# A change to a kernel

A Trainium2 kernel in raw Bass. Each change is traced through the code before it is run; then its result is given, and at the end why.

## The inputs

From the reference program:

~~~python
D_MODEL = 1024
BATCH = 1
SEQ = 128
DEPTH = 2
DEC_BATCH = 1
DEC_SEQ = 256
PAST_LEN = 128
GRID_W = 64
N_MIXERS = 2
N_HYENA_LAYERS = (DEPTH + 1) // 2
N_ATTN_LAYERS = DEPTH // 2
SHORT_CONV = 3
FILTER_HIDDEN = 64
N_BANDS = 16
POS_EMB_DIM = 1 + 2 * N_BANDS
DECAY_TARGET = 1e-2
FAST_DECAY_PCT = 0.3
SLOW_DECAY_PCT = 1.5
N_HEADS = 16
HEAD_DIM = D_MODEL // N_HEADS
WIN_ROWS = 8
WIN_COLS = 16
Q_BLOCK = 128
N_GROUPS = 4
EXPERTS_PER_GROUP = 4
N_EXPERTS = N_GROUPS * EXPERTS_PER_GROUP
TOP_K = 2
D_EXPERT = 512
DEEPNORM_ALPHA = (2 * DEPTH) ** 0.25
DEEPNORM_BETA = (8 * DEPTH) ** -0.25
LN_EPS = 1e-5
kernel_name = 'hybrid_hyena_natten_hmoe_diffusion_step'
~~~

The reference program's inputs, by name, type and shape:

~~~text
x_prompt: float32 [1, 128, 1024]
x_sample: float32 [1, 256, 1024]
cache_k: float32 [1, 1, 16, 128, 64]
cache_v: float32 [1, 1, 16, 128, 64]
c: float32 [1, 1024]
c_ctx: float32 [1024]
w_ada: float32 [2, 1024, 6144]
b_ada: float32 [2, 6144]
ln_g: float32 [2, 2, 1024]
ln_b: float32 [2, 2, 1024]
hy_w_in: float32 [1, 1024, 3072]
hy_b_in: float32 [1, 3072]
hy_conv_w: float32 [1, 3, 3072]
hy_conv_b: float32 [1, 3072]
hy_f_w1: float32 [1, 33, 64]
hy_f_b1: float32 [1, 64]
hy_f_w2: float32 [1, 64, 64]
hy_f_b2: float32 [1, 64]
hy_f_w3: float32 [1, 64, 2048]
hy_f_freq: float32 [1, 64]
hy_decay: float32 [1, 2048]
hy_d: float32 [1, 1024]
hy_w_out: float32 [1, 1024, 1024]
hy_b_out: float32 [1, 1024]
na_w_qkv: float32 [1, 1024, 3072]
na_b_qkv: float32 [1, 3072]
na_rpb: float32 [1, 16, 15, 31]
na_w_out: float32 [1, 1024, 1024]
na_b_out: float32 [1, 1024]
moe_w_group: float32 [2, 1024, 4]
moe_b_group: float32 [2, 4]
moe_w_expert: float32 [2, 1024, 16]
moe_b_expert: float32 [2, 16]
moe_w_up: float32 [2, 16, 1024, 1024]
moe_w_down: float32 [2, 16, 512, 1024]
~~~

## The kernel

This version passes the check below. Parts that the changes do not touch are left out, as marked.

~~~python
import math
from contextlib import ExitStack
import numpy as np
import concourse.bass as bass
from concourse import mybir
D = 1024
KT = D // 128
PROMPT, SAMPLE = 128, 256
TOK = PROMPT + SAMPLE
TT = TOK // 128
COND = [0, 1, 1]
DEPTH = 2
# ... lines 13 to 15 left out
PAIRS = HEADS // 2
# ... lines 17 to 24 left out
PAD = TOK + 3
# ... lines 26 to 28 left out
RING = 6
EXTRA = 5
ADA_W, IN_W, OUT_W, QKV_W = 12, 6, 2, 6
MOE_W = 3 * EXPERTS
COND_SEG = [("cond0", 0, 0, 1), ("cond1", 0, 1, 1), ("cond2", 0, 2, 2), ("cond3", 0, 11, 1),
            ("cond4", 1, 0, 1), ("cond5", 1, 1, 1), ("cond6", 1, 2, 1), ("cond7", 1, 3, 1)]
DOTS = [[4, 5, 6, 7, 8, 9, 10], [4, 5, 6, 7, 8, 9, 10, 11]]
DOT_ROWS = [4 * len(pieces) for pieces in DOTS]
# ... lines 37 to 42 left out
W_AT, W_SLOT, W_COUNT, W_PREV = {}, [], [], []
def place_weights():
    free, held, last, loads = list(range(RING)), [], {}, {}
    for name in LOAD_ORDER:
        n = PIECES.get(name, 1)
        W_AT[name] = len(W_SLOT)
# ... lines 49 to 66 left out
def ending(l):
    return [(f"out{l}_00", 1), (f"out{l}_01", 1), (f"out{l}_10", 1), (f"xf{l}_0", 2), (f"out{l}_11", 1), (f"logit{l}_0", 1), (f"tok{l}_0", 2),
            (f"out{l}_20", 1), (f"xf{l}_1", 2), (f"out{l}_21", 1), (f"logit{l}_1", 1), (f"tok{l}_1", 2),
            (f"gf{l}", 1), (f"xf{l}_2", 2), (f"logit{l}_2", 1), (f"tok{l}_2", 2), (f"rank{l}", 1)]
G_AT = {}
# ... lines 72 to 81 stand in the diff
def bank_of(g):
    shift = 0
    for first, fixed, bank in (("out0_00", "xf0_2", 4), ("xm1_0", "xm1_0", 0), ("out1_00", "xf1_2", 4)):
        if g >= G_AT[first]:
            shift = bank - G_AT[fixed] % 8
    return (g + shift) % 8
def ada_row(n):
    return 0 if n == 0 else 2 * n - 1
def ada_col(n, count):
    return min(2 * n + 2, 2 * count - 1)
V_ADA, V_CC, V_CS, V_BQK = 0, 96, 104, 112
V_BIN, V_CW, V_CB = 128, 152, 224
V_LNG, V_LNB = 248, 280
V_COLS = 312
# ... lines 96 to 160 left out
def build(nc, A, y_prompt, y_sample, new_k, new_v):
# ... lines 162 to 164 left out
    AX = mybir.AxisListType.X
    ctx = ExitStack()
    with ctx:
        origin = (nc.sbuf_base + 31) // 32 * 32
        def at(name, shape, offset, dt=f32):
            return nc.alloc_sbuf_tensor_at(name, shape, dt, offset=origin + offset)
        RA = RING * 16384
# ... lines 172 to 174 left out
        RM = RK + 24576
        RS = RM + 15872
# ... lines 177 to 181 left out
        uT = at("uT", [128, KT, PAD], RA + 12288)
# ... lines 183 to 194 left out
        x0T = at("x0T", [128, KT, PAD], RX0)
        dabs = at("dabs", [128, 2 * D], RX0)
        ones = at("ones", [1, 128], RS + 12288)
        mh2 = at("mh2", [128, TOK], RX0 + 8192)
        qT = at("qT", [128, KT, TOK], RX0)
        tok = at("tok", [128, TT, D], RTOK)
        fw3 = at("fw3", [128, D], RTOK)
# ... lines 202 to 207 stand in the diff
        rows = at("rows", [128, 2, D], RK)
        row_beta = at("row_beta", [128, D], RA + 12288)
        rows_moe = at("rows_moe", [128, 3, D], RK + 8192)
        PT = at("PT", [128, 2, 2, 384], RK)
# ... lines 212 to 215 left out
        P = at("P", [128, 3, 2, 384], RM + 4096)
# ... lines 217 to 246 left out
        ohT = at("ohT", [128, TT, 128], RM + 10496)
# ... lines 248 to 253 left out
        arow_at = [at("arow0", [128, 2, 512], RS + 12288 + 4096), at("arow1", [128, 2, 512], RS + 12288)]
# ... lines 255 to 260 left out
        yg = at("yg", [128, 2, 256], o + 6144)
        skip = at("skip", [128, D], o); o += 8192
        first = at("first", [128, V_COLS + 136], o); o += 4 * V_COLS + 544
        VT, ident, cols = first[:, 0:V_COLS], first[:, V_COLS:V_COLS + 128], first[:, V_COLS + 128:V_COLS + 136]
        mod = [at(f"mod{l}", [128, 48, 2], o + 384 * l) for l in range(2)]; o += 768
        scond = at("scond", [128, KT, 32], o); o += 1024
        cond_sum = at("cond_sum", [128, 2], o); o += 32
# ... lines 268 to 274 left out
        ps = [ctx.enter_context(nc.psum_tensor(f"bank{i}", [128, 512], f32)) for i in range(8)]
        def sem(name):
            return ctx.enter_context(nc.semaphore(name))
        w_loaded = [sem(f"w_loaded{r}") for r in range(RING + EXTRA)]
        expert_done = [sem(f"expert_done{l}") for l in range(DEPTH)]
        group_ready = sem("group_ready")
        evacuated = [sem(f"evacuated{b}") for b in range(8)]
        first_in, x_in, filt_in, rows_in, rows_moe_in, moe_in, att_in, dft_in = (
            sem(n) for n in ("first_in", "x_in", "filt_in", "rows_in", "rows_moe_in", "moe_in", "att_in", "dft_in"))
        scond_ready, mod_ready, scond_zero = sem("scond_ready"), sem("mod_ready"), sem("scond_zero")
        cond_sum_ready = sem("cond_sum_ready")
        sb_ready, dot_done = sem("sb_ready"), sem("dot_done")
        ones_ready, in0_half, row_ready = sem("ones_ready"), sem("in0_half"), sem("row_ready")
# ... lines 288 to 293 stand in the diff
        guards_ready, z_ready, z_used, u_ready, Y_ready = (
            sem(n) for n in ("guards_ready", "z_ready", "z_used", "u_ready", "Y_ready"))
        var_ready, sd_ready, mean_ready, norm_done, ln_done, dve_step = (
            sem(n) for n in ("var_ready", "sd_ready", "mean_ready", "norm_done", "ln_done", "dve_step"))
        ex_ready, ex_done, M_ready, nb_ready, idx_ready = (
            sem(n) for n in ("ex_ready", "ex_done", "M_ready", "nb_ready", "idx_ready"))
        s_ready, max_ready, p_ready, rden_ready, t_ready, pv_done, o_evac, bias_in, pad_ready = (
            sem(n) for n in ("s_ready", "max_ready", "p_ready", "rden_ready", "t_ready", "pv_done", "o_evac",
                             "bias_in", "pad_ready"))
        pt_ready = [sem(f"pt_ready{i}") for i in range(2)]
        scaled = [sem(f"scaled{i}") for i in range(2)]
        bias_in = [sem(f"bias_in{i}") for i in range(3)]
        kv_out = sem("kv_out")
        spread_ready, spread_evac, wk_ready, acc_ready, eye_ready, eps_ready = (
            sem(n) for n in ("spread_ready", "spread_evac", "wk_ready", "acc_ready", "eye_ready", "eps_ready"))
        y_out = sem("y_out")
        slots_cleared = [sem(f"slots_cleared{l}") for l in range(DEPTH)]
        slots = [nc.dram_tensor(f"slots{l}", [(MAX_BLOCKS + 4) * SLOT_TOK, D], f32).ap() for l in range(DEPTH)]
        moe_sems = []
        for l in range(DEPTH):
            moe_sems.append({n: sem(f"{n}{l}") for n in (
                "oh_pair", "oh_moved", "oh_ready", "gathered", "xgs_ready", "idx_i_ready", "slots_filled", "x_added", "rows0_in", "rows1_in", "xgT_ready", "up_ready", "sa_ready",
                "he_ready", "heT_ready", "y_ready", "ysb_ready", "yg_ready", "ohk_ready", "ohT_ready", "srow_ready", "combined")})
# ... lines 317 to 327 stand in the diff
        def cond_rows(l):
            return ring[W_SLOT[W_AT[f"sb{l}"]]]
        def wait_weights(eng, i):
            eng.wait_ge(w_loaded[W_SLOT[i]], 16 * W_COUNT[i])
        def wait_group(eng, g):
            eng.wait_ge(group_ready, g + 1)
        def wait_evacuated(eng, g):
            eng.wait_ge(evacuated[g % 8], g // 8 + 1)
        def wait_all_evacuated(eng, end):
            for g in range(end - 8, end):
                wait_evacuated(eng, g)
        @block.sync
        def _(sp):
# ... lines 341 to 353 left out
            def wait_slot_free(i):
# ... lines 355 to 369 left out
                sp.wait_ge(group_ready, last_group(j) + 1)
# ... lines 371 to 381 left out
            def experts(l):
# ... lines 383 to 395 left out
                for i in range(MOE_W):
# ... lines 397 to 403 left out
                    elif i == RING and l == 0:
                        for j in range(KT):
                            wait_evacuated(sp, G_AT["inv"] + j)
                    elif i == RING or i == RING + 1:
                        sp.wait_ge(group_ready, G_AT[f"out{l}_21"] + 1)
                        if l == 1:
                            sp.wait_ge(kv_out, 32)
                    elif i == RING + 2:
                        sp.wait_ge(group_ready, G_AT[f"tok{l}_2"] + 2)
# ... lines 413 to 425 left out
            def cond(k):
                seg, l, n0, count = COND_SEG[k]
                for n in range(count):
                    load(W_AT[seg] + n, A["w_ada"][l][:, (n0 + n) * 512:(n0 + n + 1) * 512], 8)
            def load_named(name):
                kind, _, n = name.partition("_")
# ... lines 432 to 489 left out
        def _(pool):
# ... lines 491 to 499 left out
            nc.gpsimd.memset(zt[:], 0.0).then_inc(guards_ready, 1)
            nc.gpsimd.memset(acc[:], 0.0).then_inc(guards_ready, 1)
# ... lines 502 to 504 left out
            pool.wait_ge(group_ready, G_AT["in_0"] + 4)
# ... lines 506 to 513 left out
            def load_rows(l, bias):
                row_to_all(rows[:, 0, :], bias, D).then_inc(rows_in, 16)
# ... lines 516 to 518 left out
            def moe_side(l):
# ... lines 520 to 526 left out
                nc.gpsimd.memset(yg[:], 0.0).then_inc(S["yg_ready"], 2)
                nc.gpsimd.memset(ohT[:], 0.0).then_inc(S["ohT_ready"], 1)
                for t in range(TT):
                    for h in range(2):
                        wait_evacuated(pool, G_AT[f"tok{l}_{t}"] + h)
# ... lines 532 to 539 left out
                pool.wait_ge(evacuated[G_AT[f"gf{l}"] % 8], G_AT[f"gf{l}"] // 8 + 1)
                total = whole_pairs(pool.value_load(NBi[0:1, 32:33], min_val=EXPERTS, max_val=MAX_BLOCKS))
                with pool.Fori(0, total - 1) as g:
                    pool.wait_ge(S["ysb_ready"], g + 1)
                    for c in range(2):
                        nc.gpsimd.tensor_tensor(yg[:, c, :], ysb[:], gate_s[:, c, :], ALU.mult).then_inc(S["yg_ready"], 1)
            pool.wait_ge(Y_ready, 3)
            load_rows(0, A["hy_b_out"])
            pool.wait_ge(group_ready, G_AT["inv"] + KT)
# ... lines 549 to 569 left out
        def _(pe):
            def bank(g):
                if g >= 8:
                    wait_evacuated(pe, g - 8)
                return ps[bank_of(g)]
            def mm(out, lhsT, rhs, first=True, last=True):
                return nc.tensor.matmul(out, lhsT, rhs, start=first, stop=last)
            def cond(name, l, n0, count):
                for n in range(count + 1):
                    if n < count:
                        i = W_AT[name] + n
                        out = bank(G_AT[name] + ada_row(n))
                        wait_weights(pe, i)
                        w = w_view(i, 8, 512)
                        for k in range(KT):
                            q = slice(32 * (k % 4), 32 * (k % 4) + 32)
                            last = mm(out[q, :], scond[:, k, :], w[:, k, :], k < 4, k >= 4)
                        last.then_inc(group_ready, 1)
                    if n >= 1:
                        out = bank(G_AT[name] + ada_col(n - 1, count))
                        wait_evacuated(pe, G_AT[name] + ada_row(n - 1))
                        for f in range(4):
# ... lines 592 to 597 stand in the diff
                        g = G_AT[name] + 2 * (c - conds[0]) + h
                        out = bank(g)
                        for j in range(4):
                            col = mod[l][:, first_col + 4 * h + j, c:c + 1]
                            last = mm(out[:, j * 128:(j + 1) * 128], col.to_broadcast([128, 128]), ident[:])
                        last.then_inc(group_ready, 1)
            def transpose_tiles(name, src, count):
                for j in range(count):
                    out = bank(G_AT[name] + j)
                    for t in range(TT):
                        last = nc.tensor.transpose(out[:, t * 128:(t + 1) * 128], src[:, t, j * 128:(j + 1) * 128], ident[:])
                    last.then_inc(group_ready, 1)
            def turn_tile(name, src, t):
                for h in range(2):
# ... lines 612 to 614 left out
                    last.then_inc(group_ready, 1)
            def x_block(j, t):
                return x[:, t, j * 128:(j + 1) * 128]
            def to_tokens(name, src):
                for t in range(TT):
                    for h in range(2):
# ... lines 621 to 623 left out
                        last.then_inc(group_ready, 1)
            pe.wait_ge(mlp_in, 16)
            mm(bank(G_AT["mlp0"])[0:FH, 0:TOK], fw1, feat).then_inc(group_ready, 1)
            pe.wait_ge(row_ready, 1)
            pe.wait_ge(ones_ready, 1)
            for c in range(4):
                mm(bank(G_AT["decay"] + c)[:, :], ones[:], dabs[0:1, 512 * c:512 * c + 512]).then_inc(group_ready, 1)
            pe.wait_ge(mh_ready, 1)
            mm(bank(G_AT["mlp1"])[:, 0:TOK], fw2, mh1[:]).then_inc(group_ready, 1)
# ... lines 633 to 637 left out
            for t in range(TT):
                for h in range(2):
                    for d in range(2):
                        f = slice(d * FH, (d + 1) * FH)
                        mm(bank(G_AT[f"filt{t}"] + 2 * h + d)[:, :], mh2[f, t * 128:(t + 1) * 128],
                           fw3[f, h * 512:(h + 1) * 512]).then_inc(group_ready, 1)
# ... lines 644 to 649 left out
            def spectrum_into(out, q, h, cos_src, sin_src):
                cs = slice(h * 512, (h + 1) * 512)
                for r, src in enumerate((cos_src, sin_src)):
                    if q == 0:
                        last = mm(out[r][:, :], (Cp, Sp)[r], src[:, 0, cs])
                    else:
                        for k in range(2):
                            last = mm(out[r][:, :], (Cs, Ss)[r][:, k, (q - 1) * 128:q * 128], src[:, 1 + k, cs],
                                      k == 0, k == 1)
# ... lines 659 to 665 stand in the diff
                if s == 0:
                    pe.wait_ge(in0_half, 16)
# ... lines 668 to 673 stand in the diff
                                last.then_inc(group_ready, 1)
                else:
                    wait_weights(pe, i)
                for f in range(4 if s > 0 else 0):
                    out = bank(G_AT[f"in_{s}"] + f)
                    for k in range(KT):
                        last = mm(out[:, 0:TOK], w[:, k, f * 128:(f + 1) * 128], hT0[:, k, :], k == 0, k == KT - 1)
                    last.then_inc(group_ready, 1)
                if s == 0:
                    pe.wait_ge(dft_in, 32)
                    for q in range(3):
# ... lines 685 to 700 stand in the diff
                out = bank(G_AT["inv"] + j)
                js = slice(j * 128, (j + 1) * 128)
                mm(out[:, 0:128], Y[:, 0, 0, js], Cpi, True, False)
                mm(out[:, 0:128], Y[:, 0, 1, js], Spi, False, True)
                n = 0
                for q in range(2):
                    for r in range(2):
                        last = mm(out[:, 128:TOK], Y[:, 1 + q, r, js], (Ci, Si)[r][:, q, :], n == 0, n == 3)
                        n += 1
                last.then_inc(group_ready, 1)
# ... lines 711 to 713 left out
            def project_out(l, src):
                def half(t, h):
# ... lines 716 to 721 left out
                    last.then_inc(group_ready, 1)
                def turn(t):
                    for h in range(2):
# ... lines 725 to 728 left out
                        last.then_inc(group_ready, 1)
                def logits(t):
                    out = bank(G_AT[f"logit{l}_{t}"])
                    for h in range(2):
                        wait_evacuated(pe, G_AT[f"xf{l}_{t}"] + h)
                        for k in range(4 * h, 4 * h + 4):
                            last = mm(out[:, 0:20], hT[:, k, t * 128:(t + 1) * 128], wr[:, k, :], k == 0, k == KT - 1)
                    last.then_inc(group_ready, 1)
# ... lines 737 to 758 left out
                last.then_inc(group_ready, 1)
# ... lines 760 to 762 left out
            def moe(l):
# ... lines 764 to 781 left out
                last.then_inc(group_ready, 1)
# ... lines 783 to 793 left out
                def gather(n):
                    for t in range(TT):
                        for j in range(4):
                            last = mm(ps[1 - n // 2][32 * j:32 * j + 32, 0:256], hot[n % 2][:, t, :], tok[:, t, 256 * j:256 * j + 256],
                                      t == 0, t == TT - 1)
                    last.then_inc(S["gathered"], 1)
                def combine(done, end=False):
                    for r in range(TT):
                        if r == 2:
# ... lines 803 to 809 stand in the diff
                    return last
                def groups_of(e):
                    return pe.value_load(NBi[0:1, bass.ds(e, 1)], min_val=1, max_val=MAX_NB)
                def expert(e, nb, base):
# ... lines 814 to 817 left out
                    wup = [w_view(i0 + c, 4, 1024) for c in range(2)]
# ... lines 819 to 842 left out
                    mm(ps[0][0:2, 0:2], ident[:, 0:2], ident[:, 0:2]).then_inc(expert_done[l], 1)
# ... lines 844 to 884 left out
            for s in range(4):
# ... lines 886 to 888 left out
                for f in range(4):
# ... lines 890 to 892 left out
                    last.then_inc(group_ready, 1)
            for h in range(2):
# ... lines 895 to 897 left out
                for t in range(TT):
# ... lines 899 to 901 left out
                    last.then_inc(group_ready, 1)
            for h in range(2):
# ... lines 904 to 906 left out
                last.then_inc(group_ready, 1)
# ... lines 908 to 965 left out
        def _(act):
            act.wait_ge(first_in, 16)
            act.wait_ge(scond_zero, 1)
            nc.scalar.activation(scond[:, :, 0:2].rearrange("p k c -> p c k"),
                                 VT[:, V_CC:V_CC + 16].rearrange("p (c k) -> p c k", c=2), ACT.Silu).then_inc(scond_ready, 1)
            def cond(name, l, n0, count):
                for n in range(count + 1):
                    if n < count:
                        g = G_AT[name] + ada_row(n)
                        wait_group(act, g)
                        nc.scalar.activation(arow_at[l][:, (n0 + n) % 2, :], ps[bank_of(g)][:, :], ACT.Copy
                                             ).then_inc(evacuated[g % 8], 1)
                    if n >= 1:
                        g = G_AT[name] + ada_col(n - 1, count)
                        f = 4 * (n0 + n - 1)
# ... lines 981 to 986 stand in the diff
            nc.scalar.activation(mh1[:], marg[0:FH, :], ACT.Sin).then_inc(mh_ready, 1)
            for c in range(4):
                wait_evacuated(act, G_AT["decay"] + c)
            decays(0)
# ... lines 991 to 993 left out
            cond(*COND_SEG[0])
# ... lines 995 to 997 left out
            def condition_rows(l):
                wait_weights(act, W_AT[f"sb{l}"])
                both = cond_rows(l)[:, 0:2 * D]
                nc.scalar.activation(both, both, ACT.Silu).then_inc(sb_ready, 1)
            def spectrum_sin(q):
                for h in range(2):
                    g = G_AT[f"filtK{q}"] + 2 * h + 1
                    wait_group(act, g)
                    nc.scalar.activation(K[:, q, 1, h * 512:(h + 1) * 512], ps[bank_of(g)][:, :], ACT.Copy).then_inc(evacuated[g % 8], 1)
            def modulate_odd(name, l, shift, scale, dst=hT):
                for j in range(1, KT, 2):
                    g = G_AT[name] + j
                    wait_group(act, g)
                    for c, (a, b) in enumerate(((0, PROMPT), (PROMPT, TOK))):
                        last = nc.scalar.activation(dst[:, j, a:b], ps[bank_of(g)][:, a:b], ACT.Identity,
                                                    bias=mod[l][:, shift + j, c:c + 1], scale=mod[l][:, scale + j, c:c + 1])
                    last.then_inc(evacuated[g % 8], 1)
            act.wait_ge(mod_ready, 1)
            act.wait_ge(taps_ready, 3)
# ... lines 1017 to 1022 stand in the diff
                if n >= 2:
                    act.wait_ge(z_used, n - 1)
                for a, b, at_ in SEQ_AT:
# ... lines 1026 to 1039 stand in the diff
                g = G_AT["ut"] + n
# ... lines 1041 to 1048 stand in the diff
            def deviation(n, t):
                act.wait_ge(var_ready, TT * n + t + 1)
                nc.scalar.activation(sd[:, 0, t:t + 1], mv[:, t, 1:2], ACT.Sqrt, bias=credit[:, 7:8]).then_inc(sd_ready, 1)
            def center_tile(n, t):
                act.wait_ge(mean_ready, TT * n + t + 1)
                spans = [(x[:, t, hs], hs) for hs in (slice(0, 512), slice(512, 1024))] if n % 2 == 0 else acc_spans(t)
                for i, (src, cs) in enumerate(spans):
                    ins = nc.scalar.activation(x[:, t, cs], src, ACT.Identity, bias=sd[:, 2, t:t + 1], scale=sd[:, 0, t:t + 1])
                    if len(spans) == 2 or i % 2 == 1:
                        ins.then_inc(norm_done, 1)
            def modulate_upper(name, l, shift, scale, t):
# ... lines 1060 to 1062 left out
                for j in range(4):
                    last = nc.scalar.activation(hT[:, 4 + j, t * 128:(t + 1) * 128], ps[bank_of(g)][:, j * 128:(j + 1) * 128], ACT.Identity,
                                                bias=mod[l][:, shift + 4 + j, c:c + 1], scale=mod[l][:, scale + 4 + j, c:c + 1])
                last.then_inc(evacuated[g % 8], 1)
            def rows_of(l, t):
                for h in range(2):
                    g = G_AT[f"tok{l}_{t}"] + h
                    wait_group(act, g)
                    nc.scalar.activation(tok[:, t, :].rearrange("a (j m p) -> a m j p", j=4, m=KT)[:, 4 * h:4 * h + 4, :, :],
                                         ps[bank_of(g)][:, :].rearrange("a (m j p) -> a m j p", m=4, j=4), ACT.Copy
                                         ).then_inc(evacuated[g % 8], 1)
            def moe(l):
# ... lines 1075 to 1084 left out
                nc.scalar.activation(gate_s[:].rearrange("p c n -> p (c n)"), ps[bank_of(g)][:, :], ACT.Copy).then_inc(evacuated[g % 8], 1)
                nc.scalar.activation(eye_alpha[:], ident[:], ACT.Copy, scale=ALPHA).then_inc(eye_ready, 1)
# ... lines 1087 to 1091 left out
                for k in range(2):
                    nc.scalar.activation(wk_all[:, k, :], ps[6 + k][:, 0:TOK], ACT.Copy).then_inc(spread_evac, 1)
                act.wait_ge(spread_ready, 2 * l + 2)
                nc.scalar.activation(pos_all[:, 1, :], ps[7][:, 0:TOK], ACT.Copy).then_inc(spread_evac, 1)
                for n in (1, 2):
                    act.wait_ge(S["gathered"], n + 1)
                    nc.scalar.activation(group_row[n % 2][:], ps[2 - n][:, 0:256], ACT.Copy).then_inc(S["xgs_ready"], 1)
# ... lines 1099 to 1106 left out
                def result(g):
                    act.wait_ge(S["y_ready"], g + 1)
                    act.wait_ge(S["yg_ready"], g * 2 + 2)
                    nc.scalar.activation(ysb[:], ps[1][:, 0:256], ACT.Copy).then_inc(S["ysb_ready"], 1)
# ... lines 1111 to 1141 left out
                nc.scalar.activation(sd[:, 1, 0:1], credit[:, 7:8], ACT.Copy).then_inc(rows_landed, 1)
# ... lines 1143 to 1146 left out
            for j in range(KT):
                g = G_AT["qk"] + KT + j
                wait_group(act, g)
                nc.scalar.activation(kT[:, j, :], ps[bank_of(g)][:, 0:TOK], ACT.Identity,
                                     bias=VT[:, V_BQK + KT + j:V_BQK + KT + j + 1]).then_inc(evacuated[g % 8], 1)
# ... lines 1152 to 1155 left out
            for h in range(2):
                g = G_AT["kctx"] + h
                wait_group(act, g)
                nc.scalar.activation(kst[:, h * 512:(h + 1) * 512], ps[bank_of(g)][:, :], ACT.Copy).then_inc(evacuated[g % 8], 1)
# ... lines 1160 to 1164 left out
            def exponentials(u):
                for i in range(2):
                    m = slice(2 * u + i, 2 * u + i + 1)
                    act.wait_ge(max_ready, 2 * u + i + 1)
                    if u < PAIRS:
                        if u >= 3 and i == 0:
                            act.wait_ge(t_ready, u - 2)
                        ins = nc.scalar.activation(P[:, u % 3, i, 0:128], ps[2 * (u % 2) + i][:, 0:128], ACT.Exp,
                                                   bias=nmax[:, m], accum_out=den[:, m])
                    else:
                        ins = nc.scalar.activation(P[:, u % 3, i, :], P[:, u % 3, i, :], ACT.Exp, bias=nmax[:, m],
                                                   scale=-1.0, accum_out=den[:, m])
                    ins.then_inc(p_ready, 1)
            def turned(u):
# ... lines 1179 to 1182 left out
                nc.scalar.activation(PT[:, u % 2, 0, 0:n], ps[4][:, 0:n], ACT.Copy).then_inc(pt_ready[0], 1)
# ... lines 1184 to 1192 left out
        def _(dve):
            v = nc.vector
            steps = [0]
            def link(ins):
                steps[0] += 1
                ins.then_inc(dve_step, 1)
                dve.wait_ge(dve_step, steps[0])
            v.memset(scond[:], 0.0).then_inc(scond_zero, 1)
            v.memset(credit[:, 7:8], LN_EPS).then_inc(eps_ready, 1)
            v.memset(ones[:], 1.0).then_inc(ones_ready, 1)
            dve.wait_ge(first_in, 16)
            v.tensor_reduce(cond_sum[:], ident[:].rearrange("p (j m) -> p m j", m=32)[:, 0:2, :], AX, ALU.add
# ... lines 1205 to 1212 stand in the diff
                for a in (8, 32):
                    if first <= a < to:
                        link(v.tensor_scalar_add(mod[l][:, a:a + 8, :], mod[l][:, a:a + 8, :], 1.0))
                        if (l, a) != (0, 8):
                            norm = 8 * (2 * l if a == 32 else 2 * l - 1)
                            ln_g, ln_b = (VT[:, at_ + norm:at_ + norm + 8].unsqueeze(2).to_broadcast([128, 8, 2]) for at_ in (V_LNG, V_LNB))
                            link(v.tensor_tensor(fold[:], mod[l][:, a:a + 8, :], ln_b, ALU.mult))
                            link(v.tensor_tensor(mod[l][:, a - 8:a, :], mod[l][:, a - 8:a, :], fold[:], ALU.add))
                            link(v.tensor_tensor(mod[l][:, a:a + 8, :], mod[l][:, a:a + 8, :], ln_g, ALU.mult))
            def dot_row(l, r):
                p, q = divmod(r, 4)
                n = DOTS[l][p]
                i = W_AT[f"dot{l}_{n}"]
                if r == 0:
                    dve.wait_ge(sb_ready, l + 1)
                if q == 0:
                    wait_weights(dve, i)
                scratch = cond_rows(l)[:, 2 * D:3 * D]
                for c in range(2):
                    ins = v.tensor_tensor_reduce(scratch, w_view(i, 4, D)[:, q, :], cond_rows(l)[:, c * D:(c + 1) * D], 1.0, 0.0,
                                                 ALU.mult, ALU.add, mod[l][:, 4 * n + q, c:c + 1])
                    if q == 3 and c == 1:
                        ins.then_inc(dot_done, 1)
                        dve.wait_ge(dot_done, l * len(DOTS[0]) + p + 1)
                    else:
                        link(ins)
# ... lines 1239 to 1247 left out
            for n in range(2):
# ... lines 1249 to 1252 left out
                v.tensor_scalar(arg, ps[bank_of(g)][p, 0:TOK], fcol[p, n:n + 1], fcol[p, 2:3], ALU.add, ALU.mult
                                ).then_inc(evacuated[g % 8], 1)
# ... lines 1255 to 1260 left out
                if n == 0:
                    for c in range(4):
                        g = G_AT["decay"] + c
                        wait_group(dve, g)
                        v.tensor_copy(dabs[:, 512 * c:512 * c + 512], ps[bank_of(g)][:, :]).then_inc(evacuated[g % 8], 1)
            for t in range(TT):
                dve.wait_ge(decay_ready, t + 1)
                for h in range(2):
# ... lines 1269 to 1273 left out
                    for d in range(2):
                        wait_group(dve, g + d)
                        v.tensor_tensor(ftmp[n % 2][:, d, :], ps[bank_of(g + d)][:, :],
                                        decay[:, t, d * D + h * 512:d * D + (h + 1) * 512], ALU.mult
                                        ).then_inc(evacuated[(g + d) % 8], 1)
# ... lines 1279 to 1281 left out
                    link(v.scalar_tensor_tensor(out=hsum[:, t, hs], in0=ftmp[n % 2][:, 1, :], scalar=cols[:, 3 + t:4 + t],
                                                in1=ftmp[n % 2][:, 0, :], op0=ALU.mult, op1=ALU.add))
                v.memset(credit[:, 2:3], 0.0).then_inc(taps_ready, 1)
            dve.wait_ge(taps_ready, 3)
            def spectrum_cos(q):
                dve.wait_ge(dft_in, 32)
                for h in range(2):
                    g = G_AT[f"filtK{q}"] + 2 * h
# ... lines 1290 to 1296 stand in the diff
                    g = G_AT[name] + n
                    wait_group(dve, g)
                    v.tensor_copy(gate[:, n // 2, (n % 2) * 512:(n % 2 + 1) * 512], ps[bank_of(g)][:, :]).then_inc(evacuated[g % 8], 1)
            def modulate_even(name, l, shift, scale, dst=hT):
                for j in range(0, KT, 2):
                    g = G_AT[name] + j
                    wait_group(dve, g)
                    for c, (a, b) in enumerate(((0, PROMPT), (PROMPT, TOK))):
                        last = v.tensor_scalar(dst[:, j, a:b], ps[bank_of(g)][:, a:b], mod[l][:, scale + j, c:c + 1],
                                               mod[l][:, shift + j, c:c + 1], ALU.mult, ALU.add)
                    last.then_inc(evacuated[g % 8], 1)
            dve.wait_ge(mod_ready, 1)
            dve.wait_ge(hdif_ready, 6)
            modulate_even("xm0", 0, 0, 8, hT0)
            dve.wait_ge(guards_ready, 2)
# ... lines 1312 to 1322 stand in the diff
                v.scalar_tensor_tensor(out=dst, in0=z[:, 2:2 + W], scalar=tap[2], in1=a[:, 1:1 + W],
                                       op0=ALU.mult, op1=ALU.add).then_inc(z_used, 1)
                dve.wait_ge(z_used, n + 1)
                if n == 3:
                    for q in range(3):
                        spectrum_cos(q)
                    wait_group(dve, G_AT["filtK2"] + 3)
                if part == 2:
                    ins = v.tensor_tensor(uT[:, j, 1:1 + W], uT[:, j, 1:1 + W], a[:, 1:1 + W], ALU.mult)
                    if j == KT - 1:
# ... lines 1333 to 1341 stand in the diff
                gc = G_AT[f"dft{n}"]
                wait_group(dve, gc)
                wait_group(dve, gc + 1)
                uc, us = ps[gc % 8], ps[(gc + 1) % 8]
                if n >= 2:
# ... lines 1347 to 1349 left out
                v.tensor_tensor(Y[:, q, 1, hs], uc[:, :], K[:, q, 1, hs], ALU.mult).then_inc(evacuated[gc % 8], 1)
                dve.wait_ge(evacuated[gc % 8], gc // 8 + 1)
                v.tensor_tensor(ytmp[n % 2][:, 1, :], us[:, :], K[:, q, 0, hs], ALU.mult).then_inc(evacuated[(gc + 1) % 8], 1)
                wait_evacuated(dve, gc + 1)
                if h == 0:
                    v.memset(credit[:, 5:6], 0.0).then_inc(tmp_ready, 1)
                    v.tensor_tensor(Y[:, q, 1, hs], Y[:, q, 1, hs], ytmp[n % 2][:, 1, :], ALU.add).then_inc(Y_ready, 1)
# ... lines 1357 to 1364 stand in the diff
                g = G_AT["inv"] + j
                wait_group(dve, g)
                for a, b, at_ in SEQ_AT:
                    last = v.tensor_tensor(yT[:, j, a:b], ps[bank_of(g)][:, a:b], x0T[:, j, at_:at_ + b - a], ALU.mult)
                last.then_inc(evacuated[g % 8], 1)
            gates("gm0")
# ... lines 1371 to 1380 left out
            def affine_b(t, beta):
                v.tensor_tensor(x[:, t, :], x[:, t, :], beta, ALU.add).then_inc(ln_done, 1)
            def modulate_lower(name, l, shift, scale, t, half=0):
# ... lines 1384 to 1390 left out
                last.then_inc(evacuated[g % 8], 1)
            def add_logits(l, t):
# ... lines 1393 to 1395 left out
                ins = v.tensor_tensor(Lg[:, t, :], ps[bank_of(g)][:, 0:20], br[:], ALU.add)
                ins.then_inc(evacuated[g % 8], 1)
                dve.wait_ge(evacuated[g % 8], g // 8 + 1)
            def residual(l):
# ... lines 1400 to 1410 left out
                def add_projection(t):
                    for h in range(OUT_W):
# ... lines 1413 to 1415 left out
                        v.tensor_tensor(tmp[:, h, :], ps[bank_of(g)][:, :], gate[:, COND[t], hs], ALU.mult).then_inc(evacuated[g % 8], 1)
# ... lines 1417 to 1421 left out
                for t in range(TT):
# ... lines 1423 to 1426 left out
                    wait_group(dve, G_AT[f"xf{l}_{t}"] + 1)
# ... lines 1428 to 1437 left out
            def moe(l):
# ... lines 1439 to 1457 left out
                v.tensor_tensor(Msel[:, 0:TT, :], M12[:, 0:TT, :], M12[:, TT:2 * TT, :], ALU.add).then_inc(M_ready, 1)
# ... lines 1459 to 1477 left out
                v.scalar_tensor_tensor(out=pos[:], in0=nbase[:, 16:32].unsqueeze(1).to_broadcast([128, TT, 16]),
                                       scalar=float(SLOT_TOK), in1=rk, op0=ALU.mult, op1=ALU.add).then_inc(evacuated[g % 8], 1)
# ... lines 1480 to 1588 left out
            def maximum(u):
                dve.wait_ge(s_ready, u + 1)
                for i in range(2):
                    S, m = ps[2 * (u % 2) + i], nmax[:, 2 * u + i:2 * u + i + 1]
                    if u < PAIRS:
                        ins = v.reduce_max(m, S[:, 0:PROMPT], AX, negate=True)
                    else:
# ... lines 1596 to 1599 left out
                        ins = v.tensor_tensor_reduce(P[:, u % 3, i, :], S[:, 0:384], bm[:, (u - PAIRS) % 3, i, :], -1.0, 3.0e38,
# ... lines 1601 to 1665 left out
~~~

## The check

Each version is built for the chip and then run in the instruction-level simulator with its race detector on. The run must end, and the outputs must be finite and agree with the reference within bounds. A version can fail by a data race, a semaphore race, a deadlock, NaN or inf, wrong values, a read of memory that it has not written, or a refusal by the build. The simulator fills memory that was never written with NaN and refuses most reads of bytes that still belong to an earlier tile.

## Change 1, to the kernel above

~~~diff
--- before.py
+++ after.py
@@ -72,10 +72,11 @@
 _at = 0
 for _name, _n in [("mlp0", 1), ("decay", 4), ("mlp1", 1), ("filt0", 4), ("cond0", 2), ("filt1", 4), ("cond1", 2), ("filt2", 4), ("cond2", 4),
                   ("xm0", 8),
-                  *[p for s in range(IN_W) for p in ((f"in_{s}", 4), *([(f"filtK{q}", 4) for q in range(3)] if s == 0 else []),
-                                                     *([(f"cond{s - 1}", 2)] if s >= 4 else []))],
-                  ("ut", 6), ("dft0", 2), ("dft1", 2), ("cond5", 2), ("dft2", 2), ("dft3", 2), ("cond6", 2),
-                  ("dft4", 2), ("dft5", 2), ("cond7", 2), ("inv", 8), ("gm0", 4), *ending(0),
+                  *[p for s in range(IN_W) for p in ((f"in_{s}", 4), *([(f"filtK{q}", 4) for q in range(3)] if s == 0 else []))
+                    if s < 5],
+                  ("cond3", 1), ("in_5", 4), ("cond3_sum", 1), ("cond4", 1),
+                  ("ut", 6), ("cond4_sum", 1), ("dft0", 2), ("dft1", 2), ("cond5", 1), ("dft2", 2), ("cond5_sum", 1), ("dft3", 2), ("cond6", 1),
+                  ("dft4", 2), ("cond6_sum", 1), ("cond7", 1), ("dft5", 2), ("cond7_sum", 1), ("inv", 8), ("gm0", 4), *ending(0),
                   ("xm1_0", 2), ("xm1_1", 2), ("xm1_2", 2), ("qk", 16), ("v", 6), ("kctx", 2), ("gm1a", 2), ("gm1b", 2), *ending(1)]:
     G_AT[_name] = _at
     _at += _n
@@ -202,6 +203,15 @@
         ftmp = [at("ftmp0", [128, 2, 512], RTOK + 8192), at("ftmp1", [128, 2, 512], RM + 10240)]
         zt = at("zt", [128, 2, PAD + 1], RM + 10240)
         acc = at("acc", [128, PAD + 1], RM + 10240 + 2 * (PAD + 1) * 4)
+        acc_odd = at("acc_odd", [128, PAD + 1], RA)
+        def acc_at(n):
+            return acc_odd[:] if n % 2 == 1 and n > 4 else acc[:]
+        def acc_before(n):
+            if n == 0:
+                return None
+            if n <= 4:
+                return n - 1
+            return n - 2 if n != 5 else None
         yT = at("yT", [128, KT, TOK], RK + 12288)
         decay = at("decay", [128, 3, 2 * D], RK)
         K = at("K", [128, 3, 2, D], RK)
@@ -288,6 +298,7 @@
         rows_landed = sem("rows_landed")
         marg_ready, mh_ready, decay_ready, taps_ready = (
             sem(n) for n in ("marg_ready", "mh_ready", "decay_ready", "taps_ready"))
+        tap_ready = sem("tap_ready")
         mlp_in, dabs_in, hdif_ready = sem("mlp_in"), sem("dabs_in"), sem("hdif_ready")
         tmp_ready, Y_moved = sem("tmp_ready"), sem("Y_moved")
         ftmp_ready, hsum_ready = sem("ftmp_ready"), sem("hsum_ready")
@@ -317,11 +328,11 @@
         block = ctx.enter_context(nc.Block())
         def whole_pairs(total):
             return (total >> 1) * 2 + 1
-        def acc_at(t, o):
+        def bank_at(t, o):
             return ps[2 + o][:, 256 * t:256 * t + 256] if t < 2 else ps[6 + o // 2][:, 256 * (o % 2):256 * (o % 2) + 256]
         def acc_spans(t):
             if t < 2:
-                return [(acc_at(t, o), slice(256 * o, 256 * o + 256)) for o in range(4)]
+                return [(bank_at(t, o), slice(256 * o, 256 * o + 256)) for o in range(4)]
             return [(ps[6 + h][:, :], slice(512 * h, 512 * h + 512)) for h in range(2)]
         def w_view(i, k, n):
             return ring[W_SLOT[i]][:, :].rearrange("p (k n) -> p k n", k=k)
@@ -592,6 +603,23 @@
                             last = mm(out[:, 2 * f:2 * f + 2],
                                       arow_at[l][:, (n0 + n - 1) % 2, f * 128:(f + 1) * 128], cond_sum[:])
                         last.then_inc(group_ready, 1)
+            def cond_rows_of(k):
+                name, l, n0, _ = COND_SEG[k]
+                i = W_AT[name]
+                out = bank(G_AT[name])
+                wait_weights(pe, i)
+                w = w_view(i, 8, 512)
+                for j in range(KT):
+                    q = slice(32 * (j % 4), 32 * (j % 4) + 32)
+                    last = mm(out[q, :], scond[:, j, :], w[:, j, :], j < 4, j >= 4)
+                last.then_inc(group_ready, 1)
+            def cond_sum_of(k):
+                name, l, n0, _ = COND_SEG[k]
+                out = bank(G_AT[f"{name}_sum"])
+                wait_evacuated(pe, G_AT[name])
+                for f in range(4):
+                    last = mm(out[:, 2 * f:2 * f + 2], arow_at[l][:, n0 % 2, f * 128:(f + 1) * 128], cond_sum[:])
+                last.then_inc(group_ready, 1)
             def gates(name, l, first_col, conds=(0, 1)):
                 for c in conds:
                     for h in range(2):
@@ -659,7 +687,6 @@
                     last.then_inc(group_ready, 1)
             pe.wait_ge(x_in, 32)
             transpose_tiles("xm0", x, KT)
-            wait_all_evacuated(pe, G_AT["xm0"] + KT)
             for s in range(IN_W):
                 i = W_AT[f"in_{s}"]
                 w = w_view(i, 8, 512)
@@ -668,6 +695,7 @@
                     for k in range(KT):
                         if k == KT // 2:
                             wait_weights(pe, i)
+                        wait_evacuated(pe, G_AT["xm0"] + k)
                         for f in range(4):
                             last = mm(bank(G_AT["in_0"] + f)[:, 0:TOK], w[:, k, f * 128:(f + 1) * 128], hT0[:, k, :], k == 0, k == KT - 1)
                             if k == KT - 1:
@@ -685,16 +713,26 @@
                         for h in range(2):
                             out = [bank(G_AT[f"filtK{q}"] + 2 * h + r) for r in range(2)]
                             spectrum_into(out, q, h, hsum, hdif)
-                if s >= 4:
-                    cond(*COND_SEG[s - 1])
+                if s == 4:
+                    cond_rows_of(3)
+            cond_sum_of(3)
+            cond_rows_of(4)
             pe.wait_ge(u_ready, 1)
             to_tokens("ut", lambda j, t: uT[:, j, TILE_AT[t]:TILE_AT[t] + 128])
-            wait_all_evacuated(pe, G_AT["dft0"])
+            cond_sum_of(4)
+            for n in range(6):
+                wait_evacuated(pe, G_AT["ut"] + n)
             for n in range(6):
                 out = [bank(G_AT[f"dft{n}"] + r) for r in range(2)]
                 spectrum_into(out, n // 2, n % 2, tok, tok)
-                if n % 2 == 1:
-                    cond(*COND_SEG[5 + n // 2])
+                if n in (1, 3):
+                    cond_rows_of(5 + n // 2)
+                elif n == 2:
+                    cond_sum_of(5)
+                elif n == 4:
+                    cond_sum_of(6)
+                    cond_rows_of(7)
+            cond_sum_of(7)
             pe.wait_ge(Y_ready, 3)
             pe.wait_ge(Y_moved, 9)
             for j in range(KT):
@@ -803,7 +841,7 @@
                             pe.wait_ge(S["combined"], done)
                         for o in range(4):
                             t = ((2, 0, 1), (0, 1, 2))[o % 2][r]
-                            last = mm(acc_at(t, o), ohT[32 * o:32 * o + 32, t, :], yg[32 * o:32 * o + 32, COND[t], :], False,
+                            last = mm(bank_at(t, o), ohT[32 * o:32 * o + 32, t, :], yg[32 * o:32 * o + 32, COND[t], :], False,
                                       end and r + o % 2 >= 2)
                         if r == 0:
                             last.then_inc(S["combined"], 1)
@@ -981,6 +1019,17 @@
                         wait_group(act, g)
                         nc.scalar.activation(mod[l][:, f:f + 4, :].rearrange("p f c -> p (f c)"), ps[bank_of(g)][:, 0:8],
                                              ACT.Copy).then_inc(evacuated[g % 8], 1)
+            def cond_rows_copied(k):
+                name, l, n0, _ = COND_SEG[k]
+                g = G_AT[name]
+                wait_group(act, g)
+                nc.scalar.activation(arow_at[l][:, n0 % 2, :], ps[bank_of(g)][:, :], ACT.Copy).then_inc(evacuated[g % 8], 1)
+            def cond_sum_copied(k):
+                name, l, n0, _ = COND_SEG[k]
+                g = G_AT[f"{name}_sum"]
+                wait_group(act, g)
+                nc.scalar.activation(mod[l][:, 4 * n0:4 * n0 + 4, :].rearrange("p f c -> p (f c)"), ps[bank_of(g)][:, 0:8],
+                                     ACT.Copy).then_inc(evacuated[g % 8], 1)
             def decays(t):
                 nc.scalar.activation(decay[:, t, :], dabs[:], ACT.Exp, scale=cols[:, t:t + 1]).then_inc(decay_ready, 1)
             act.wait_ge(marg_ready, 1)
@@ -1017,6 +1066,13 @@
             act.wait_ge(hdif_ready, 6)
             modulate_odd("xm0", 0, 0, 8, hT0)
             act.wait_ge(guards_ready, 2)
+            def middle_tap(n):
+                wait_evacuated(act, G_AT[f"in_{n // 4}"] + n % 4)
+                before = acc_before(n)
+                if before is not None:
+                    act.wait_ge(z_used, before + 1)
+                nc.scalar.activation(acc_at(n)[:, 1:PAD - 1], zt[:, n % 2, 1:PAD - 1], ACT.Identity,
+                                     bias=VT[:, V_CB + n:V_CB + n + 1], scale=VT[:, V_CW + 24 + n:V_CW + 24 + n + 1]).then_inc(tap_ready, 1)
             for n in range(24):
                 g = G_AT[f"in_{n // 4}"] + n % 4
                 wait_group(act, g)
@@ -1026,14 +1082,19 @@
                     last = nc.scalar.activation(zt[:, n % 2, at_:at_ + b - a], ps[bank_of(g)][:, a:b], ACT.Identity,
                                                 bias=VT[:, V_BIN + n:V_BIN + n + 1])
                 last.then_inc(evacuated[g % 8], 1)
+                if n > 0:
+                    middle_tap(n - 1)
                 if n == 3:
                     act.wait_ge(taps_ready, 3)
                     for q in range(3):
                         spectrum_sin(q)
                 if n == 2:
                     condition_rows(0)
-                if n % 4 == 3 and n > 16:
-                    cond(*COND_SEG[n // 4 - 1])
+                if n == 19:
+                    cond_rows_copied(3)
+            middle_tap(23)
+            cond_sum_copied(3)
+            cond_rows_copied(4)
             act.wait_ge(z_used, 24)
             act.wait_ge(u_ready, 1)
             for n in range(6):
@@ -1041,8 +1102,10 @@
                 wait_group(act, g)
                 nc.scalar.activation(tok[:, n // 2, (n % 2) * 512:(n % 2 + 1) * 512], ps[bank_of(g)][:, :], ACT.Copy
                                      ).then_inc(evacuated[g % 8], 1)
+            cond_sum_copied(4)
             for k in (5, 6, 7):
-                cond(*COND_SEG[k])
+                cond_rows_copied(k)
+                cond_sum_copied(k)
             def normalize(n, t):
                 deviation(n, t)
                 center_tile(n, t)
@@ -1205,8 +1268,7 @@
                             ).then_inc(cond_sum_ready, 1)
             def cond_done(l, first, to, seg):
                 if seg is not None:
-                    name, _, _, count = seg
-                    wait_all_evacuated(dve, G_AT[name] + 2 * count)
+                    wait_all_evacuated(dve, seg)
                 link(v.tensor_tensor(mod[l][:, first:to, :], mod[l][:, first:to, :],
                                      VT[:, V_ADA + 48 * l + first:V_ADA + 48 * l + to].unsqueeze(2
                                      ).to_broadcast([128, to - first, 2]), ALU.add))
@@ -1290,7 +1352,7 @@
                     hs = slice(h * 512, (h + 1) * 512)
                     wait_group(dve, g)
                     v.tensor_tensor(K[:, q, 0, hs], ps[bank_of(g)][:, :], skip[:, hs], ALU.add).then_inc(evacuated[g % 8], 1)
-            cond_done(0, 0, 16, COND_SEG[2])
+            cond_done(0, 0, 16, G_AT["cond2"] + 4)
             v.memset(credit[:, 3:4], 0.0).then_inc(mod_ready, 1)
             def gates(name):
                 for n in range(4):
@@ -1312,11 +1374,10 @@
             for n in range(24):
                 g = G_AT[f"in_{n // 4}"] + n % 4
                 part, j = divmod(n, KT)
-                wait_evacuated(dve, g)
-                z, a = zt[:, n % 2, :], acc[:]
+                dve.wait_ge(tap_ready, n + 1)
+                z, a = zt[:, n % 2, :], acc_at(n)
                 W = PAD - 2
                 tap = [VT[:, V_CW + 24 * i + n:V_CW + 24 * i + n + 1] for i in range(3)]
-                link(v.tensor_scalar(a[:, 1:1 + W], z[:, 1:1 + W], tap[1], VT[:, V_CB + n:V_CB + n + 1], ALU.mult, ALU.add))
                 link(v.scalar_tensor_tensor(out=a[:, 1:1 + W], in0=z[:, 0:W], scalar=tap[0], in1=a[:, 1:1 + W],
                                             op0=ALU.mult, op1=ALU.add))
                 dst = (x0T[:, j, 1:1 + W], uT[:, j, 1:1 + W], a[:, 1:1 + W])[part]
@@ -1333,9 +1394,11 @@
                         ins.then_inc(u_ready, 1)
                     else:
                         link(ins)
-                if n >= 3:
-                    for r in range(DOT_ROWS[0] * (n - 3) // 21, DOT_ROWS[0] * (n - 2) // 21):
+                if 3 <= n < 22:
+                    for r in range((DOT_ROWS[0] - 3) * (n - 3) // 19, (DOT_ROWS[0] - 3) * (n - 2) // 19):
                         dot_row(0, r)
+            for r in range(DOT_ROWS[0] - 3, DOT_ROWS[0]):
+                dot_row(0, r)
             for n in range(6):
                 q, h = divmod(n, 2)
                 hs = slice(h * 512, (h + 1) * 512)
@@ -1357,8 +1420,8 @@
                     dve.wait_ge(Y_ready, q + 1)
                 else:
                     v.memset(credit[:, 5:6], 0.0).then_inc(tmp_ready, 1)
-            cond_done(0, 16, 48, COND_SEG[3])
-            cond_done(1, 0, 16, COND_SEG[7])
+            cond_done(0, 16, 48, G_AT["cond7_sum"] + 1)
+            cond_done(1, 0, 16, None)
             v.memset(credit[:, 4:5], 0.0).then_inc(mod_ready, 1)
             dve.wait_ge(mod_ready, 2)
             for j in range(KT):
~~~

### Trace

1. Hunks in order.
- Group table: each of cond3..cond7 splits into a row group and a `_sum` group, and in_5 moves between cond3 and cond3_sum.
- `acc_odd` [128, PAD+1] at RA, plus `acc_at(n)` and `acc_before(n)`.
- New semaphore `tap_ready`; the MoE helper `acc_at(t, o)` becomes `bank_at`, also in `acc_spans` and `combine`.
- PE: `cond_rows_of` and `cond_sum_of`. The whole wait on xm0 becomes one wait per k. The loop over s, ut and the dft groups are re-ordered.
- ACT: `cond_rows_copied`, `cond_sum_copied` and `middle_tap`, which writes acc and increments `tap_ready`.
- DVE: `cond_done` takes a group number. The first tap op is gone and the wait is now `tap_ready`. Dot rows are spread over n = 3..21 with three after the loop.

2. Numbering. mlp0 0, decay 1-4, mlp1 5, filt0 6, cond0 10, filt1 12, cond1 16, filt2 18, cond2 22-25, xm0 26-33, in_0 34-37, filtK 38-49, in_1 50, in_2 54, in_3 58, in_4 62-65. Then cond3 66, in_5 67-70, cond3_sum 71, cond4 72, ut 73-78, cond4_sum 79, dft0 80, dft1 82, cond5 84, dft2 85, cond5_sum 87, dft3 88, cond6 90, dft4 91, cond6_sum 93, cond7 94, dft5 95, cond7_sum 97, inv 98. The old table also puts inv at 98, so later bank numbers stand.

3. Does PE issue in that order? s=4 gives 62-65 then 66; s=5 gives 67-70; then 71, 72, ut 73-78, 79. The dft loop: n=0 80-81; n=1 82-83 and 84; n=2 85-86 and 87; n=3 88-89 and 90 (5 + 3//2 = 6); n=4 91-92, 93, 94; n=5 95-96; then 97. Every `group_ready` count agrees with its group.

4. Do PE and ACT block each other? ACT takes 66 at n=19, after 65; 67-70 in the loop; then 71, 72, 73-78, 79, 84, 87, 90, 93, 94, 97. PE's 71 waits for evacuation of 66, which ACT performs before it needs 67. 87 waits for 84 and for bank user 79, both earlier on ACT. 88 waits for 80, which DVE evacuates after its own loop. No cycle shows.

5. arow slots. cond6 (n0=2) reuses slot 0 of cond4. ACT copied sum 79 after `wait_group` on it, so PE's read had finished. cond7 reuses slot 1 after 87 in the same way. cond3 is alone on arow0 slot 1 by then.

6. `cond_done(0, 16, 48, 98)` waits for 90..97. Bank 7 holds 71, 79, 87 and 95, so the wait for 95 covers sums 3, 4 and 5. 93 and 97 are waited for directly. `None` for layer 1 follows on the same engine after those waits. This closes.

7. Removed xm0 wait. For k=0..7, PE executes `wait_evacuated(pe, G_AT["xm0"] + k)` before reading `hT0[:, k, :]`. All eight are seen by the end of s=0, so s=1..5 are covered. `bank(34..37)` asks for evacuation of 26..29 as well; DVE and ACT deliver these without in_0.

8. Dot rows. DOT_ROWS[0] = 28. n=3 gives range(0, 1), n=12 gives range(11, 13), n=21 gives range(23, 25); the tail does 25, 26, 27. All 28 run once. `sb_ready` comes from ACT at n=2, after middle_tap(1), whose z_used wait needs only DVE trip 0. No block there.

9. Bytes of acc_odd. It takes 388 × 4 = 1552 bytes from RA, below uT at RA + 12288. Its other owners at RA are in left-out lines, so no conclusion is drawn about them. Its first write, tap 5, comes after ACT's `spectrum_sin` at n=3 waited for group 49, so the filter transforms had been read. Columns 1..PAD-2 are written by ACT, and DVE reads 1:1+W with W = PAD-2: the same columns, so nothing unwritten is read.

10. ACT's operands: SBUF zt in, [128,1] bias and scale, SBUF out. This is legal for ScalarE. It waits for the evacuation increment of the zt write, so the same-engine read is covered. zt reuse: writing zt for n waits for `z_used` ≥ n-1, which DVE reaches only after `tap_ready` of n-2, so both readers are finished.

11. acc reuse. What does `z_used` prove? DVE's last stt carries `.then_inc(z_used, 1)`. For part 2 its dst is `a`, and afterwards comes `v.tensor_tensor(uT..., uT..., a[:, 1:1 + W], ALU.mult)`, another read of the accumulator. So for n ≥ 16, z_used = n+1 is posted before the final read of acc_at(n). `middle_tap(n)` waits for `acc_before(n) + 1` = n-1, which is too small by itself to protect that read.

12. Does another wait hide it? Take tap 18, which overwrites acc, used by trip 16. It is issued in ACT trip 19, after ACT waited for `z_used` ≥ 18. The 18th increment is from DVE trip 17, issued after trip 16's multiply passed `link(ins)`. Tap 18 is therefore ordered behind the multiply. The same holds for tap 22 in trip 23: z_used ≥ 22 comes from trip 21, after trip 20's link.

13. The last trip differs. `middle_tap(23)` stands after the loop, with no trip 24 to wait for z_used ≥ 23. Its waits are evacuation of group 70, which is ACT's own, and z_used ≥ acc_before(23)+1 = 22. The largest z_used value ACT has seen is 22. DVE posts 22 at the stt of trip 21, then passes `dve.wait_ge(z_used, 22)` and runs the uT multiply with a = acc_at(21) = acc_odd. Tap 23 writes acc_at(23) = acc_odd, columns 1..385, the same bytes.

14. Could PE or SP carry the order? ACT's last external waits are group 70 and z_used 22. Group 70 feeds the very zt write that precedes the tap. Its bank wait is on 62, and no printed wait ties PE's in_5 to DVE's multiply of trip 21. `tap_ready` runs from ACT to DVE, the opposite direction. DVE trip 22 also requires only tap 23's predecessor. So read and write are unordered. In time, ACT has two zt activations and tap 22 between, so the multiply probably finishes first and values may be right; that is distance, not order.

15. Remaining places. ut: ACT waits for `z_used` 24 and `u_ready` before tok. MoE uses of the old `acc_at` in the printed lines are all renamed. Neither adds a fault.

16. Weighing. Numbering, banks, arow slots, dot counts and taps 0..22 close. The open pair is ACT's tap 23 write of acc_odd against DVE's trip 21 multiply read, held apart only by z_used ≥ 22, which precedes that read. It exists on every schedule, so the race detector is expected to report it; wrong values would need unlucky timing. The forecast is a data race.

Verdict before the run: it fails with a data race (chance of passing: 12 in 100).

### Result

The version deadlocked.

~~~text
DeadlockException: Deadlock detected!
simulate(): machine quiescent with 18 timeline(s) still parked — deadlock:
  core 0 I-1408: parked on SemWait { wait: SyncWait { sync_type: semaphore, id: 120, ant_name: Some("evacuated6"), wait_mode: sem_ge_imm, wait_value: Some(5), wait_reg: None }, receive_overhead_ns: 12 }
  core 0 I-187: parked on SemWait { wait: SyncWait { sync_type: semaphore, id: 135, ant_name: Some("dot_done"), wait_mode: sem_ge_imm, wait_value: Some(1), wait_reg: None }, receive_overhead_ns: 0 }
  core 0 I-6772: parked on SemWait { wait: SyncWait { sync_type: semaphore, id: 113, ant_name: Some("group_ready"), wait_mode: sem_ge_imm, wait_value: Some(48), wait_reg: None }, receive_overhead_ns: 8 }
  core 0 I-7825: parked on SemWait { wait: SyncWait { sync_type: semaphore, id: 144, ant_name: Some("tap_ready"), wait_mode: sem_ge_imm, wait_value: Some(4), wait_reg: None }, receive_overhead_ns: 7 }
  core 0 I-972: parked on SemWait { wait: SyncWait { sync_type: semaphore, id: 148, ant_name: Some("tmp_ready"), wait_mode: sem_ge_imm, wait_value: Some(1), wait_reg: None }, receive_overhead_ns: 35 }
[cut]
~~~

## Trying a fix

The printed part of the message closes a cycle. `tap_ready` 4 is DVE in trip 3, waiting for tap 3. `group_ready` 48 is ACT in `spectrum_sin(2)`, waiting for group 47. `evacuated6` 5 is PE at `bank(46)`, waiting for group 38, which `spectrum_cos(0)` evacuates in DVE's trip 3. ACT issues tap 3 only in trip 4, after `spectrum_sin`. The new `dve.wait_ge(tap_ready, n + 1)` set this off: the old wait needed only group 37. SP's `dot_done` 1 likely follows. The repair must let DVE reach `spectrum_cos` with the taps ACT issued before the sines: trip 2, one changed line. The race of step 13 also stands: tap 23 needs `z_used` 23, which follows trip 21's linked multiply.

~~~diff
--- before.py
+++ after.py
@@ -1093,4 +1093,5 @@
                 if n == 19:
                     cond_rows_copied(3)
+            act.wait_ge(z_used, 23)
             middle_tap(23)
             cond_sum_copied(3)
@@ -1385,5 +1386,5 @@
                                        op0=ALU.mult, op1=ALU.add).then_inc(z_used, 1)
                 dve.wait_ge(z_used, n + 1)
-                if n == 3:
+                if n == 2:
                     for q in range(3):
                         spectrum_cos(q)
~~~

Trip 2 needs tap 2, which ACT issues before `spectrum_sin`, so cosines and sines can drain PE's groups 38 to 49 together. `z_used` 23 needs only tap 22, already issued, so the added wait closes no cycle. The remaining risk is a load hidden in left-out lines: rows 11 and 15 now end in trips 12 and 15, which need in_3 and in_4 through the tap's lookahead. Unprinted owners of `acc_odd`'s bytes are a smaller risk. Chance of passing: 77 in 100.

The patched version passed the check.

The run confirms that the cycle is gone; it was not run on a chip. The fault is cured, and the moved tap stays on ACT. The wait for `z_used` 23, not tested alone, asks more order than trip 21's multiply alone: tap 23 now also follows trip 21's dot rows 23 and 24 and both of trip 22's tap instructions on DVE. The try's "needs only tap 22" left out those rows; row 24 waits for the load of `dot0_10`, and SP's waits before that load are in left-out lines. DVE waits for the filters a trip earlier. "through the tap's lookahead" holds for in_4, while trip 12 itself is in in_3. The load risk was a guess at left-out lines.

## Why change 1 failed

The rule is from the code: each engine's in-order stream holds the event that another engine needs. The Trainium skill's PSUM page says the ScalarE and VectorE queues are strict FIFO. The same waits would hang a chip (not run). Before the change, what DVE's trip 3 needed from ACT to reach `spectrum_cos` was an evacuation that ACT did before `spectrum_sin`.

The trace in hindsight. Step 4 failed. "No cycle shows" rested on groups from 66 up; the filtK groups 38 to 49, where ACT and DVE share the evacuation of one run, were not walked. Step 9 even placed tap 5 "after ACT's `spectrum_sin` at n=3" and did not ask what DVE needs before that. Printed lines were enough: `middle_tap(n - 1)` above `if n == 3`, `spectrum_cos` below the `tap_ready` wait, and `wait_evacuated(pe, g - 8)`.

Step 16 ranked the tap 23 overwrite first, though every schedule stops in trip 3. Its statement that taps 0..22 close is false as well: tap 3 is never issued. The overwrite follows from the printed waits of steps 11 to 14, but the failing run did not reach it. The patched version orders it with `act.wait_ge(z_used, 23)`: trip 22 posts that count after `link(ins)` of trip 21's multiply.

To carry over. When work moves from one engine to another and is delayed by a loop trip, walk any trip that holds an extra block ahead of the delayed instruction: check that no wait in that block depends, through PSUM bank reuse or otherwise, on work that another engine does only after that instruction.
